# A change to a kernel

A Trainium2 kernel in Tile for eight cores. Each change is traced through the code before it is run; then its result is given, and at the end why.

## The reference

~~~python
import jax, jax.numpy as jnp
from jax import lax
import numpy as np
D_MODEL = 1024
BATCH = 1
SEQ = 1024
DEPTH = 1
MEM_LEN = 256
GLA_HEADS = 4
GLA_DK = 64
GLA_DV = 128
GLA_RANK = 16
GLA_TAU = 16.0
GLA_CHUNK = 64
GLA_QK = GLA_HEADS * GLA_DK
GLA_V = GLA_HEADS * GLA_DV
FOX_HEADS = 4
FOX_HD = 128
FOX_W = FOX_HEADS * FOX_HD
FOX_BLOCK = 128
MEM_HEADS = 4
MEM_HD = 128
MEM_W = MEM_HEADS * MEM_HD
N_BRANCH = 3
BRANCH_W = 512
D_FF = -(-8 * D_MODEL // (3 * 256)) * 256
EPS = 1e-6
IN_SIZES = (GLA_QK, GLA_QK, GLA_V, GLA_V, GLA_RANK,
            FOX_W, FOX_W, FOX_W, FOX_HEADS,
            MEM_W,
            N_BRANCH * D_MODEL)
IN_WIDTH = sum(IN_SIZES)
IN_OFFSETS = tuple(int(o) for o in np.cumsum(IN_SIZES)[:-1])
kernel_name = "hybrid_gla_fox_mem_parallel_trunk"
def _rmsnorm(x, g):
    xf = x.astype(jnp.float32)
    y = xf * lax.rsqrt(jnp.mean(xf * xf, axis=-1, keepdims=True) + EPS)
    return (y * g.astype(jnp.float32)).astype(x.dtype)
def _heads(t, n):
    b, s, w = t.shape
    return t.reshape(b, s, n, w // n).transpose(0, 2, 1, 3)
def _merge(t):
    b, h, s, d = t.shape
    return t.transpose(0, 2, 1, 3).reshape(b, s, h * d)
def _gla(q, k, v, log_a):
    out_dtype = v.dtype
    b, h, s, dk = q.shape
    dv = v.shape[-1]
    c = GLA_CHUNK
    n = s // c
    qc = (q.astype(jnp.float32) * (GLA_DK ** -0.5)).reshape(b, h, n, c, dk)
    kc = k.astype(jnp.float32).reshape(b, h, n, c, dk)
    vc = v.astype(jnp.float32).reshape(b, h, n, c, dv)
    cum = jnp.cumsum(log_a.astype(jnp.float32).reshape(b, h, n, c, dk), axis=-2)
    cum_last = cum[..., -1:, :]
    q_in = qc * jnp.exp(cum)
    k_in = kc * jnp.exp(-cum)
    k_out = kc * jnp.exp(cum_last - cum)
    tril = jnp.tril(jnp.ones((c, c), dtype=bool))
    attn = jnp.where(tril, jnp.einsum('bhncd,bhnsd->bhncs', q_in, k_in), 0.0)
    o_intra = jnp.einsum('bhncs,bhnsv->bhncv', attn, vc)
    chunk_state = jnp.einsum('bhncd,bhncv->bhndv', k_out, vc)
    decay = jnp.exp(cum_last[..., 0, :])
    def step(state, inp):
        d, cs = inp
        return d[..., None] * state + cs, state
    _, s_in = lax.scan(step, jnp.zeros((b, h, dk, dv), jnp.float32),
                       (jnp.moveaxis(decay, 2, 0), jnp.moveaxis(chunk_state, 2, 0)))
    s_in = jnp.moveaxis(s_in, 0, 2)
    o_inter = jnp.einsum('bhncd,bhndv->bhncv', q_in, s_in)
    return (o_intra + o_inter).reshape(b, h, s, dv).astype(out_dtype)
def _fox(q, k, v, log_f):
    b, h, s, hd = q.shape
    nb = s // FOX_BLOCK
    scale = hd ** -0.5
    cum = jnp.cumsum(log_f, axis=-1)
    qb = jnp.moveaxis(q.reshape(b, h, nb, FOX_BLOCK, hd), 2, 0)
    cb = jnp.moveaxis(cum.reshape(b, h, nb, FOX_BLOCK), 2, 0)
    starts = jnp.arange(nb, dtype=jnp.int32) * FOX_BLOCK
    kpos = jnp.arange(s, dtype=jnp.int32)
    def block(args):
        q_i, c_i, i0 = args
        logits = (jnp.einsum('bhqd,bhkd->bhqk', q_i, k).astype(jnp.float32) * scale
                  + c_i[..., None] - cum[:, :, None, :])
        qpos = i0 + jnp.arange(FOX_BLOCK, dtype=jnp.int32)
        mask = kpos[None, :] <= qpos[:, None]
        p = jax.nn.softmax(jnp.where(mask, logits, -jnp.inf), axis=-1)
        return jnp.einsum('bhqk,bhkd->bhqd', p.astype(v.dtype), v)
    out = lax.map(block, (qb, cb, starts))
    return jnp.moveaxis(out, 0, 2).reshape(b, h, s, hd)
def _cross(q, k, v):
    logits = jnp.einsum('bhqd,bhkd->bhqk', q, k).astype(jnp.float32) * (q.shape[-1] ** -0.5)
    p = jax.nn.softmax(logits, axis=-1)
    return jnp.einsum('bhqk,bhkd->bhqd', p.astype(v.dtype), v)
def setup_float32(seed: int = 0) -> dict:
    key = jax.random.key(0)
    ks = jax.random.split(key, 24)
    L, D = DEPTH, D_MODEL
    def nrm(k, shape, scale):
        return jax.random.normal(k, shape, jnp.float32) * scale
    def gain(k, shape):
        return 1.0 + 0.02 * jax.random.normal(k, shape, jnp.float32)
    return {
        "x": nrm(ks[0], (BATCH, SEQ, D), 1.0),
        "mem": nrm(ks[1], (BATCH, MEM_LEN, D), 1.0),
        "g_mix": gain(ks[2], (L, D)),
        "w_in": nrm(ks[3], (L, D, IN_WIDTH), D ** -0.5),
        "w_gla_a2": nrm(ks[4], (L, GLA_RANK, GLA_QK), GLA_RANK ** -0.5),
        "b_gla_a": nrm(ks[5], (L, GLA_QK), 0.1),
        "g_gla_out": gain(ks[6], (L, GLA_V)),
        "b_fox_f": nrm(ks[7], (L, FOX_HEADS), 0.1),
        "g_fox_q": gain(ks[8], (L, FOX_HD)),
        "g_fox_k": gain(ks[9], (L, FOX_HD)),
        "g_mem": gain(ks[10], (L, D)),
        "w_mem_kv": nrm(ks[11], (L, D, 2 * MEM_W), D ** -0.5),
        "g_mem_q": gain(ks[12], (L, MEM_HD)),
        "g_mem_k": gain(ks[13], (L, MEM_HD)),
        "b_gate": nrm(ks[14], (L, N_BRANCH * D), 0.1),
        "w_branch": nrm(ks[15], (L, N_BRANCH, BRANCH_W, D), BRANCH_W ** -0.5),
        "w_out": nrm(ks[16], (L, D, D), D ** -0.5),
        "g_ffn": gain(ks[17], (L, D)),
        "w_ffn_gate": nrm(ks[18], (L, D, D_FF), D ** -0.5),
        "w_ffn_up": nrm(ks[19], (L, D, D_FF), D ** -0.5),
        "w_ffn_down": nrm(ks[20], (L, D_FF, D), D_FF ** -0.5),
    }
def reference_float32(x, mem, g_mix, w_in, w_gla_a2, b_gla_a, g_gla_out, b_fox_f, g_fox_q, g_fox_k,
              g_mem, w_mem_kv, g_mem_q, g_mem_k, b_gate, w_branch, w_out,
              g_ffn, w_ffn_gate, w_ffn_up, w_ffn_down):
    for l in range(DEPTH):
        h = _rmsnorm(x, g_mix[l])
        proj = h @ w_in[l]
        (gq, gk, gv, gg, ga1, fq, fk, fv, ff, mq, bg) = jnp.split(proj, IN_OFFSETS, axis=-1)
        log_a = jax.nn.log_sigmoid((ga1 @ w_gla_a2[l] + b_gla_a[l]).astype(jnp.float32)) / GLA_TAU
        o_gla = _gla(_heads(gq, GLA_HEADS), _heads(gk, GLA_HEADS), _heads(gv, GLA_HEADS),
                     _heads(log_a, GLA_HEADS))
        o_gla = _rmsnorm(o_gla, g_gla_out[l].reshape(GLA_HEADS, 1, GLA_DV))
        y_gla = _merge(o_gla) * jax.nn.silu(gg)
        log_f = jax.nn.log_sigmoid((ff + b_fox_f[l]).astype(jnp.float32)).transpose(0, 2, 1)
        o_fox = _fox(_rmsnorm(_heads(fq, FOX_HEADS), g_fox_q[l]),
                     _rmsnorm(_heads(fk, FOX_HEADS), g_fox_k[l]),
                     _heads(fv, FOX_HEADS), log_f)
        y_fox = _merge(o_fox)
        mkv = _rmsnorm(mem, g_mem[l]) @ w_mem_kv[l]
        mk, mv = jnp.split(mkv, 2, axis=-1)
        o_mem = _cross(_rmsnorm(_heads(mq, MEM_HEADS), g_mem_q[l]),
                       _rmsnorm(_heads(mk, MEM_HEADS), g_mem_k[l]),
                       _heads(mv, MEM_HEADS))
        y_mem = _merge(o_mem)
        gates = jax.nn.sigmoid(bg + b_gate[l])
        merged = None
        for i, y_b in enumerate((y_gla, y_fox, y_mem)):
            term = gates[..., i * D_MODEL:(i + 1) * D_MODEL] * (y_b @ w_branch[l, i])
            merged = term if merged is None else merged + term
        x = x + merged @ w_out[l]
        h2 = _rmsnorm(x, g_ffn[l])
        x = x + (jax.nn.silu(h2 @ w_ffn_gate[l]) * (h2 @ w_ffn_up[l])) @ w_ffn_down[l]
    return x
_drawn_inputs = setup_float32
def setup_float32(seed=0):
    import zlib
    import numpy as np
    out = dict(_drawn_inputs(seed))
    spreads = {}
    factors = {'g_mix': 3.068,
     'b_gla_a': 3.701,
     'g_gla_out': 8.0,
     'b_fox_f': 5.207,
     'g_fox_q': 8.0,
     'g_fox_k': 8.0,
     'g_mem': 8.0,
     'g_mem_q': 8.0,
     'g_mem_k': 8.0,
     'b_gate': 3.035,
     'g_ffn': 11.713}
    for name, (base, spread) in spreads.items():
        noise = np.random.default_rng([zlib.crc32(name.encode()), seed]).standard_normal(out[name].shape)
        drawn = base * np.exp(spread * noise) if base else spread * noise
        out[name] = __import__('jax').numpy.asarray(drawn.astype(out[name].dtype))
    for name, factor in factors.items():
        out[name] = (out[name] * factor).astype(out[name].dtype)
    return out
def setup_inputs():
    return {k: jnp.asarray(v).astype(jnp.bfloat16) for k, v in setup_float32(0).items()}
def reference(**inputs):
    out = reference_float32(**{k: v.astype(jnp.float32) for k, v in inputs.items()})
    return jax.tree.map(lambda v: v.astype(jnp.bfloat16), out)
~~~

## The kernel

This version passes the check below. Parts that the changes do not touch are left out, as marked.

~~~python
from contextlib import ExitStack
import numpy as np
import concourse.bass as bass
from concourse import mybir
from concourse.kernels.custom_comms.operand import get_peer_info
from concourse.libnrt import PhysicalAddress, logical_to_physical_core_id
F32 = mybir.dt.float32
BF = mybir.dt.bfloat16
ACT = mybir.ActivationFunctionType
ALU = mybir.AluOpType
AX = mybir.AxisListType
D = 1024
RG = [list(range(8))]
HD = 128
EPS = 1e-6
NEG = -1.0e30
HEADC = ("core_a", "core_b")
ALLC = ("core_a", "core_b", "hbm")
GQ, GK, GV, GG, GA, FQ, FK, FV, FF_, MQ, BG = 0, 256, 512, 1024, 1536, 1552, 2064, 2576, 3088, 3092, 3604
DFF = 2816
HID = DFF // 8
WPIPE = 3
def input_shard_spec():
    return {
        "w_gla_a2": (None, None, HEADC),
        "b_gla_a": (None, HEADC),
        "g_gla_out": (None, HEADC),
        "b_fox_f": (None, HEADC),
        "w_branch": (None, None, None, ALLC),
        "w_ffn_gate": (None, None, ALLC),
        "w_ffn_up": (None, None, ALLC),
    }
def peer(arm, rank):
    base = arm.logical - arm.logical % 8
    pa = PhysicalAddress.from_phys(logical_to_physical_core_id(base + rank, arm.node_id_4), node_id=arm.node_id_4)
    i = get_peer_info(arm.pa, pa)
    return dict(pid=i.peer_pid, routing_id=i.peer_routing_id, dma_engine_mask=i.peer_dma_mask)
def kernel(tc, ins, outs):
# ... lines 39 to 70 left out
    ):
        def bank(tag, bufs):
            def f(shape=(128, 512)):
                return ps.tile(list(shape), F32, name=tag, tag=tag, bufs=bufs)
            return f
        mm_ps, fx_ps, sm_ps, gp_ps = bank("mm", 2), bank("fx", 2), bank("sm", 1), bank("gp", 1)
        def swap_halves(dst, src, ns):
            with tc.collective(replica_groups=RG, shared_outs=[dst], sems=1, alternate_barrier_sems=True) as cc:
                (recv,) = cc.sems
                for arm in tc.SwitchCoreId([mybir.EngineType.Pool], n=128):
                    cc.remote_dma(dst, src, remote_sem=recv, **peer(arm, arm.logical % 8 ^ 1))
                cc.wait_inc(recv, 16, acquire=[dst], expected_ns=ns)
        def tp_ps(shape=(128, 1024)):
            return ps.tile(list(shape), BF, name="tp", tag="tp", bufs=2)
        def warm(n, after):
            t = gp_ps()
            with tc.issue_after(after.ins):
                for _ in range(n):
                    nc.tensor.matmul(t[:], lhsT=idb, rhs=hT2[:, 0, 0, :], start=True, stop=True)
        k32 = pp.tile([128, 516], F32, name="k32")
        kbf = pp.tile([128, 384], BF, name="kbf")
# ... lines 92 to 94 left out
        idb, mqk, m01 = (kbf[:, n * 128:(n + 1) * 128] for n in range(3))
        ones32 = pp.tile([128, 128], F32, name="ones32")
        nc.gpsimd.memset(ones32[:], 1.0)
        oneb = pp.tile([128, 128], BF, name="oneb")
        nc.gpsimd.memset(oneb[:], 1.0)
        epsb = pp.tile([128, 1], F32, name="epsb")
        nc.gpsimd.memset(epsb[:], EPS)
        def rsqrt_act(dst, src):
            nc.scalar.activation(dst, src, ACT.Ln, bias=epsb[:])
            nc.scalar.activation(dst, dst, ACT.Exp, scale=-0.5)
        def rsqrt_dve(pool, dst, src):
            n = src.shape[1]
            xe = pool.tile([128, n], F32, name="nr_x", tag="nr_x", bufs=2)
            xh = pool.tile([128, n], F32, name="nr_h", tag="nr_h", bufs=2)
            t = pool.tile([128, n], F32, name="nr_t", tag="nr_t", bufs=2)
            I32 = mybir.dt.int32
            nc.vector.tensor_scalar(xe[:], src, EPS, None, ALU.add)
            nc.vector.tensor_scalar(xh[:], src, EPS, -0.5, ALU.add, ALU.mult)
            nc.vector.tensor_scalar(t[:].bitcast(I32), xe[:].bitcast(I32), 1, None, ALU.arith_shift_right)
            nc.vector.tensor_scalar(dst.bitcast(I32), t[:].bitcast(I32), -1.0, float(0x5F3759DF), ALU.mult, ALU.add)
            for _ in range(2):
                nc.vector.tensor_tensor(t[:], dst, dst, ALU.mult)
                nc.vector.tensor_tensor(t[:], t[:], xh[:], ALU.mult)
                nc.vector.scalar_tensor_tensor(dst, t[:], 1.5, dst, ALU.add, ALU.mult)
        wprev = []
        def wload(dst, src):
            d = nc.sync.dma_start(dst, src)
            wprev.append(d)
            if len(wprev) > WPIPE:
                tc.add_manual_dep(
                    d.ins, wprev[-1 - WPIPE].ins.name,
                    mybir.DependencyInfo(mybir.DependencyClass.Sync, mybir.DependencyReason.DATA),
                    reason="bound the loads in flight",
                )
            return d
        hT2 = pp.tile([128, 2, 8, 512], BF, name="hT")
        hT = hT2[:, 0]
        wgu = pp.tile([128, 2, 8, HID], BF, name="wgu")
        wg = pp.tile([128, 8, 384], BF, name="wg")
        wb = pp.tile([128, 12, 128], BF, name="wb")
        vecs = pp.tile([128, 32], F32, name="vecs")
        gqk = pp.tile([128, 2], F32, name="gqk")
        hbg = pp.tile([128, 3], F32, name="hbg")
        ms = pp.tile([128, 10], F32, name="ms")
        rs = pp.tile([128, 10], F32, name="rs")
        rsbc = pp.tile([128, 1024], BF, name="rsbc")
        late = ExitStack()
        with tc.sbuf_pool(name="yp", bufs=1, reuse_waits="tile") as yp, \
             tc.sbuf_pool(name="x2", bufs=1, reuse_waits="tile") as x2:
          with tc.sbuf_pool(name="x1", bufs=1, side="right") as xp:
            def xload(src, eng):
                t = xp.tile([128, D], BF, name="xt", tag="xt", bufs=6)
                eng.dma_start(t[:], src)
                return t
            xt_own = [xload(x[bass.ds(p * 512 + j * 128, 128), :], nc.sync) for j in range(4)]
            vrow = yp.tile([32, 128], BF, name="vrow")
            vmix = yp.tile([8, 128], BF, name="vmix")
            nc.scalar.dma_start(vmix[:], ins["g_mix"][0].rearrange("(k p) -> k p", p=128))
            bff_b = yp.tile([128, 1], BF, name="bff_b")
            nc.scalar.dma_start(bff_b[:], ins["b_fox_f"][:, :].to_broadcast([128, 1]))
            bff = yp.tile([128, 1], F32, name="bff")
# ... lines 156 to 161 left out
            wa2 = yp.tile([17, 64], BF, name="wa2")
            nc.gpsimd.dma_start(wa2[0:16, :], ins["w_gla_a2"][0])
            nc.gpsimd.dma_start(wa2[16:17, :], ins["b_gla_a"][:, :])
            whd = xp.tile([128, 8, 913], BF, name="whd")
            wsrc = w_in.rearrange("(k p) f -> p k f", p=128)
            def load_head(dst, off, n, mul):
                with nc.allow_non_contiguous_dma(reason="one forget-gate column"):
                    wload(whd[:, :, dst:dst + n], wsrc[:, :, bass.ds(h * mul + off, n)])
# ... lines 170 to 184 left out
            mvalid = yp.tile([128, 1], F32, name="mvalid")
            nc.sync.dma_start(mvalid[:], t32[:, bass.ds(p + 514, 1)])
            xt_mem = [xload(mem[j * 128:(j + 1) * 128, :], nc.sync) for j in range(2)]
            wkv = xp.tile([128, 8, 256], BF, name="wkv")
# ... lines 189 to 192 left out
            for b in (1, 2, 0):
                wload(wg4[:, :, b, :], wsrc[:, :, bass.ds(pid * 128 + BG + b * D, 128)])
            wload(wb[:], ins["w_branch"][0].rearrange("i (h p) n -> p (i h) n", p=128))
            gmix_t = pp.tile([128, 8], F32, name="gmix_t")
# ... lines 197 to 199 left out
            gmix, gmem, gffn = gmix_t[:], vecs[:, 8:16], vecs[:, 16:24]
            def gain_T(xt, dst, g):
                tp = tp_ps([128, 8, 128])
                for k in range(8):
                    nc.tensor.transpose(tp[:, k, :], xt[:, k * 128:(k + 1) * 128], idb)
                nc.vector.tensor_tensor(
                    dst[:, 0:5, :], tp[:, 0:5, :],
                    g[:, 0:5].unsqueeze(2).to_broadcast([128, 5, 128]), ALU.mult)
                for k in range(5, 8):
                    nc.scalar.activation(dst[:, k, :], tp[:, k, :], ACT.Copy, scale=g[:, k:k + 1])
            def mean_sq(xt, n):
                junk = xp.tile([128, D], BF, name="junk", tag="junk", bufs=2)
                if n % 2:
                    nc.scalar.activation(junk[:], xt[:], ACT.Square, scale=D ** -0.5, accum_out=ms[:, n:n + 1])
                else:
                    nc.vector.tensor_tensor_reduce(junk[:], xt[:], xt[:], 1.0 / D, 0.0, ALU.mult, ALU.add, ms[:, n:n + 1])
            kvo = yp.tile([128, 1040], BF, name="kvo")
            dge = yp.tile([128, 6, 128], BF, name="dge")
            def eps_diag(a, b, o):
                t = yp.tile([128, 4], F32, name="epc", tag="epc", bufs=2)
                nc.vector.tensor_scalar(t[:, 0:b - a], ms[:, a:b], EPS, EPS, ALU.add, ALU.mult)
                for n in range(b - a):
                    nc.vector.tensor_scalar(dge[:, o + n, :], idb, t[:, n:n + 1], None, ALU.mult)
# ... lines 223 to 228 left out
            pcc = pstack.enter_context(tc.collective(
                replica_groups=RG, shared_outs=[hT2[:, 1], kvo[:]], sems=2, alternate_barrier_sems=True))
            def to_partner(n, dst, src, ns):
                for arm in tc.SwitchCoreId([mybir.EngineType.Pool], n=128):
                    pcc.remote_dma(dst, src, remote_sem=pcc.sems[n], **peer(arm, arm.logical % 8 ^ 1))
                pcc.wait_inc(pcc.sems[n], 16, acquire=[dst], expected_ns=ns)
            to_partner(0, hT2[:, 1], hT2[:, 0], 8000)
            def proj_T(w, src, n, o, gain, hi, lo, sbank=None):
# ... lines 237 to 239 left out
                sq = xp.tile([128, 512], BF, name="sq", tag="sq", bufs=2)
# ... lines 241 to 245 left out
                r = xp.tile([128, 512], F32, name="rq", tag="rq", bufs=2)
# ... lines 247 to 250 left out
                else:
                    f = xp.tile([128, 512], F32, name="qf", tag="qf", bufs=1)
# ... lines 253 to 256 left out
            bun = yp.tile([128, 1040], BF, name="bun")
# ... lines 258 to 262 left out
            zf = yp.tile([128, 4], F32, name="zf")
# ... lines 264 to 276 left out
            zlf = yp.tile([128, 4], F32, name="zlf")
# ... lines 278 to 280 left out
            lf = yp.tile([128, 4], F32, name="lf")
            nc.vector.scalar_tensor_tensor(lf[:], zf[:], 0.0, zlf[:], ALU.min, ALU.subtract)
            lpre = yp.tile([128, 4], F32, name="lpre")
            lsuf = yp.tile([128, 4], F32, name="lsuf")
# ... lines 285 to 294 left out
            ncj = yp.tile([128, 4], F32, name="ncj")
            nc.vector.tensor_scalar(ncj[:], cps[:, 0, :], -1.0, None, ALU.mult)
            cown = yp.tile([128, 4, 3], BF, name="cown")
            def split3(dst, src):
                t = yp.tile([128, 4], F32, name="sp3", tag="sp3", bufs=2)
                s3 = src.unsqueeze(2)
                nc.vector.tensor_copy(dst[:, :, 0:1], s3)
                nc.vector.tensor_tensor(t[:].unsqueeze(2), s3, dst[:, :, 0:1], ALU.subtract)
                nc.vector.tensor_copy(dst[:, :, 1:2], t[:].unsqueeze(2))
                nc.vector.tensor_tensor(dst[:, :, 2:3], t[:].unsqueeze(2), dst[:, :, 1:2], ALU.subtract)
# ... lines 305 to 316 left out
            qT = yp.tile([128, 2, 512], BF, name="qT")
            mqT = yp.tile([128, 2, 512], BF, name="mqT")
            proj_T(whd[:, :, 128:256], hT, 512, 0, gqk[:, 0:1], qT[:, 0, :], qT[:, 1, :])
            memT = xp.tile([128, 8, 256], BF, name="memT")
# ... lines 321 to 325 left out
            dg2 = x2.tile([128, 8, 128], BF, name="dg", tag="dg", bufs=1)
# ... lines 327 to 334 left out
            p2 = yp.tile([128, 4, 400], F32, name="p2")
            gvb = yp.tile([128, 4, 144], BF, name="gvb")
# ... lines 337 to 343 left out
            mkT = yp.tile([128, 256], BF, name="mkT")
            last_ln = proj_T(wkv[:, :, 0:128], memT, 256, 4, None, mkT[:], None)
            mv = yp.tile([128, 2, 128], BF, name="mv")
# ... lines 347 to 354 left out
            coth = yp.tile([128, 4, 3], BF, name="coth")
            nc.vector.tensor_copy(coth[:], kvo[:, 1024:1036].rearrange("p (t c) -> p t c", t=4))
            nc.vector.tensor_scalar(coth[:, :, 0:1], coth[:, :, 0:1], mvalid[:], None, ALU.add)
            crow = yp.tile([3, 8, 128], BF, name="crow")
# ... lines 359 to 363 left out
            z = xp.tile([128, 4, 64], F32, name="z")
            gaT = xp.tile([32, 512], BF, name="gaT")
# ... lines 366 to 375 left out
            zl = xp.tile([128, 4, 64], F32, name="zl")
# ... lines 377 to 379 left out
            la = xp.tile([128, 4, 64], F32, name="la")
# ... lines 381 to 384 left out
            dec = yp.tile([64, 8], F32, name="dec")
# ... lines 386 to 390 left out
            e3 = xp.tile([128, 4, 64], F32, name="e3")
            e1 = xp.tile([128, 4, 64], F32, name="e1")
            e2 = xp.tile([128, 4, 64], F32, name="e2")
# ... lines 394 to 397 left out
            qi = yp.tile([128, 4, 64], BF, name="qi")
            ki = yp.tile([128, 4, 64], BF, name="ki")
            ko = yp.tile([128, 2, 4, 64], BF, name="ko")
# ... lines 401 to 405 left out
            S32 = yp.tile([64, 9, 128], F32, name="S32")
            dc = yp.tile([64, 8], F32, name="dc")
# ... lines 408 to 418 left out
            T_own = yp.tile([64, 128], BF, name="T_own")
            nc.vector.tensor_copy(T_own[:], S32[:, 8, :])
            T_oth = yp.tile([64, 128], BF, name="T_oth")
            swap_halves(T_oth[:], T_own[:], 4000)
# ... lines 423 to 426 left out
            ybuf = [x2.tile([128, 8, 512], BF, name=f"ybuf{b}") for b in range(3)]
            yT = yp.tile([128, 3, 512], BF, name="yT")
            ystack = ExitStack()
            ycc = ystack.enter_context(tc.collective(replica_groups=RG, shared_outs=[t[:] for t in ybuf], sems=3))
            def send_y(b):
                inc = ycc.remote_dma_broadcast_einops(ybuf[b][:], yT[:, b, :], remote_sem=ycc.sems[b],
                                                      repeat="R p f -> S p R f")
                ycc.wait_inc(ycc.sems[b], inc, acquire=[ybuf[b][:]])
            PT = x2.tile([128, 8, 512], BF, name="PT")
            def fox(j):
                w = (j + 1) * 128
                spo, spw = (fx_ps(), fx_ps()) if j % 2 == 0 else (mm_ps(), mm_ps())
                for q in range(2):
                    nc.tensor.matmul(spo[:], lhsT=qT[:, q, j * 128:(j + 1) * 128], rhs=kT_o, start=(q == 0), stop=False)
                nc.tensor.matmul(spo[:], lhsT=oneb[0:3, :], rhs=cr[:, 0:512], start=False, stop=True)
                for q in range(2):
                    nc.tensor.matmul(spw[:, 0:w], lhsT=qT[:, q, j * 128:(j + 1) * 128], rhs=kT_own[:, 0:w],
                                     start=(q == 0), stop=False, skip_group_check=True)
                nc.tensor.matmul(spw[:, 0:w], lhsT=oneb[0:3, :], rhs=cr[:, 512:512 + w], start=False, stop=False,
                                 skip_group_check=True)
                nc.tensor.matmul(spw[:, w - 128:w], lhsT=idb, rhs=mqk, start=False, stop=True, skip_group_check=True)
                st = yp.tile([128, 6], F32, name="st", tag="st", bufs=2)
                nc.vector.tensor_reduce(st[:, 0:1], spo[:], AX.X, ALU.max, negate=True)
                nc.vector.tensor_reduce(st[:, 1:2], spw[:, 0:w], AX.X, ALU.max, negate=True)
                nc.vector.tensor_tensor(st[:, 2:3], st[:, 0:1], st[:, 1:2], ALU.min)
                P = x2.tile([128, 1024], BF, name="P", tag="P", bufs=2)
                nc.scalar.activation(P[:, 0:512], spo[:], ACT.Exp, bias=st[:, 2:3], accum_out=st[:, 3:4])
                nc.scalar.activation(P[:, 512:512 + w], spw[:, 0:w], ACT.Exp, bias=st[:, 2:3], accum_out=st[:, 4:5])
                nc.vector.tensor_tensor(st[:, 5:6], st[:, 3:4], st[:, 4:5], ALU.add)
                nc.vector.reciprocal(st[:, 5:6], st[:, 5:6])
                nc.vector.tensor_scalar(P[:, 0:512 + w], P[:, 0:512 + w], st[:, 5:6], None, ALU.mult)
                tp = tp_ps([128, 8, 128])
                nk = 5 + j
                for t in range(nk):
                    nc.tensor.transpose(tp[:, t, :], P[:, t * 128:(t + 1) * 128], idb)
                nc.vector.tensor_copy(PT[:, 0:4, j * 128:(j + 1) * 128], tp[:, 0:4, :])
                nc.scalar.copy(PT[:, 4:nk, j * 128:(j + 1) * 128], tp[:, 4:nk, :])
# ... lines 464 to 477 left out
            qkT = yp.tile([64, 2, 4, 128], BF, name="qkT")
# ... lines 479 to 482 left out
            aT = yp.tile([128, 4, 128], BF, name="aT")
            nc.vector.tensor_tensor(aT[:], at[:], m01.unsqueeze(1).to_broadcast([128, 4, 128]), ALU.mult)
            S0 = yp.tile([64, 128], F32, name="S0")
            pf = yp.tile([128, 1], F32, name="pf")
            nc.vector.tensor_scalar(pf[:], mvalid[:], NEG / 2, None, ALU.is_gt)
            nc.vector.tensor_scalar(S0[:], T_oth[:], pf[0:64, :], None, ALU.mult)
            Sb = yp.tile([64, 8, 128], BF, name="Sb")
            nc.scalar.copy(Sb[:], S32[:, 0:8, :])
            Sd = x2.tile([64, 8, 128], BF, name="Sd", tag="dg", bufs=1)
            for n in range(8):
                nc.scalar.activation(Sd[:, n, :], S0[:], ACT.Copy, scale=dc[:, n:n + 1])
            gss = yp.tile([128, 4], F32, name="gss")
            po = sm_ps([128, 4, 128])
            for j in range(4):
                nc.tensor.matmul(po[:, j, :], lhsT=aT[:, j, :], rhs=gv[j], start=True, stop=False, skip_group_check=True)
                for b in range(2):
                    nc.tensor.matmul(po[b * 64:(b + 1) * 64, j, :], lhsT=qkT[:, 0, j, b * 64:(b + 1) * 64],
                                     rhs=Sb[:, 2 * j + b, :], start=False, stop=False, skip_group_check=True)
                    nc.tensor.matmul(po[b * 64:(b + 1) * 64, j, :], lhsT=qkT[:, 0, j, b * 64:(b + 1) * 64],
                                     rhs=Sd[:, 2 * j + b, :], start=False, stop=(b == 1), skip_group_check=True)
                junk = yp.tile([128, 128], BF, name="junkq", tag="junkq", bufs=2)
                nc.scalar.activation(junk[:], po[:, j, :], ACT.Square, scale=HD ** -0.5, accum_out=gss[:, j:j + 1])
            grs = yp.tile([128, 4], F32, name="grs")
            rsqrt_dve(yp, grs[:], gss[:])
            th = x2.tile([128, 4, 128], F32, name="th")
# ... lines 508 to 510 left out
            yg = x2.tile([128, 4, 128], BF, name="yg", tag="b1", bufs=1)
# ... lines 512 to 518 left out
            mmx = yp.tile([128, 4], F32, name="mmx")
            ml = yp.tile([128, 4], F32, name="ml")
            mP = yp.tile([128, 4, 256], BF, name="mP")
            for jj in range(2):
                msc = mm_ps([128, 2, 256])
                for j in range(2):
                    for q in range(2):
                        c0 = (2 * jj + j) * 128
                        nc.tensor.matmul(msc[:, j, :], lhsT=mqT[:, q, c0:c0 + 128], rhs=mkT[:], start=(q == 0), stop=(q == 1))
                nc.vector.tensor_reduce(mmx[:, 2 * jj:2 * jj + 2], msc[:], AX.X, ALU.max, negate=True)
                for j in range(2):
                    a = 2 * jj + j
                    nc.scalar.activation(mP[:, a, :], msc[:, j, :], ACT.Exp, bias=mmx[:, a:a + 1], accum_out=ml[:, a:a + 1])
            nc.vector.reciprocal(ml[:], ml[:])
            nc.vector.tensor_tensor(mP[:], mP[:], ml[:].unsqueeze(2).to_broadcast([128, 4, 256]), ALU.mult)
            mPT = yp.tile([128, 2, 4, 128], BF, name="mPT")
            tpp = tp_ps([128, 2, 4, 128])
            for b in range(2):
                for j in range(4):
                    nc.tensor.transpose(tpp[:, b, j, :], mP[:, j, b * 128:(b + 1) * 128], idb)
            nc.vector.tensor_copy(mPT[:], tpp[:])
            po = mm_ps()
            for b in range(2):
                nc.tensor.matmul(po[:], lhsT=mv[:, b, :], rhs=mPT[:, b].rearrange("p j q -> p (j q)"),
                                 start=(b == 0), stop=(b == 1))
            nc.scalar.copy(yT[:, 2, :], po[:])
            send_y(2)
          lp = late.enter_context(tc.sbuf_pool(name="lp", bufs=1, side="right", reuse_waits="tile"))
          if True:
            wout = lp.tile([128, 8, 1024], BF, name="wout")
            wd = [lp.tile([128, 8, 1024], BF, name=f"wd{b}") for b in range(3)]
# ... lines 550 to 562 left out
            gts = x2.tile([128, 3, 1024], BF, name="gts")
            for b in (1, 2, 0):
                for ph in range(2):
# ... lines 566 to 570 left out
                    gs = x2.tile([128, 512], F32, name="gs", tag="f2", bufs=2)
# ... lines 572 to 574 left out
            mT = lp.tile([128, 1024], BF, name="mT")
            acc = [lp.tile([128, 512], F32, name="acc", tag="acc", bufs=2) for _ in range(2)]
            for n_, b in enumerate((1, 2, 0)):
                for a in range(2):
# ... lines 579 to 585 left out
                    else:
                        t = x2.tile([128, 512], F32, name="gt", tag="f2", bufs=2)
# ... lines 588 to 590 left out
            mrec = pp.tile([128, 8, 128], BF, name="mrec")
            warm(8, bmm)
            with tc.collective(replica_groups=RG, shared_outs=[mrec[:]], sems=1) as cc:
                (recv,) = cc.sems
                inc = cc.remote_dma_broadcast_einops(
                    mrec[:], mT[:].rearrange("p (s r) -> p s r", s=8), remote_sem=recv, rearrange="R p S r -> S p R r")
                cc.wait_inc(recv, inc, acquire=[mrec[:]])
        with tc.sbuf_pool(name="zp", bufs=1, reuse_waits="tile") as zp_:
            xo = zp_.tile([128, D], BF, name="xo")
            nc.sync.dma_start(xo[:], x[bass.ds(pid * 128, 128), :])
            x1 = zp_.tile([128, D], F32, name="x1")
            ms3 = zp_.tile([128, 4], F32, name="ms3")
            ha = [zp_.tile([128, 8, 256], BF, name=f"h2a{c}") for c in range(4)]
            rsall = zp_.tile([128, 8, 128], BF, name="rsall")
# ... lines 605 to 608 left out
            for c in range(4):
# ... lines 610 to 613 left out
                x1b = zp_.tile([128, 256], BF, name="x1b", tag="x1b", bufs=2)
# ... lines 615 to 618 left out
                h2T = zp_.tile([128, 2, 128], BF, name="h2T", tag="h2T", bufs=4)
                nc.vector.tensor_tensor(h2T[:], tp[:], gffn[:, 2 * c:2 * c + 2].unsqueeze(2).to_broadcast([128, 2, 128]), ALU.mult)
                inc = hcc.remote_dma_broadcast_einops(ha[c][:], h2T[:].rearrange("p k r -> p (k r)"),
                                                      remote_sem=hcc.sems[c], repeat="R p f -> S p R f")
                hcc.wait_inc(hcc.sems[c], inc, acquire=[ha[c][:]])
                nc.vector.scalar_tensor_tensor(x1[:, cols], op[:], 0.5, xo[:, cols], ALU.mult, ALU.add)
                junk = zp_.tile([128, 256], BF, name="junkx", tag="junkx", bufs=2)
                nc.scalar.activation(junk[:], x1[:, cols], ACT.Square, scale=D ** -0.5, accum_out=ms3[:, c:c + 1])
            warm(12, tmm)
            mst = zp_.tile([128, 1], F32, name="mst")
            nc.vector.tensor_reduce(mst[:], ms3[:], AX.X, ALU.add)
            rs3 = zp_.tile([128, 1], F32, name="rs3")
            rsqrt_dve(zp_, rs3[:], mst[:])
            dg3 = zp_.tile([128, 128], BF, name="dg3")
# ... lines 633 to 635 left out
            rsrow = zp_.tile([128, 128], BF, name="rsrow")
            nc.vector.tensor_copy(rsrow[:], rp[:])
            inc = hcc.remote_dma_broadcast_einops(rsall[:], rsrow[:], remote_sem=hcc.sems[4], repeat="R p f -> S p R f")
            hcc.wait_inc(hcc.sems[4], inc, acquire=[rsall[:]])
            hstack.close()
            actT = [zp_.tile([128, 8, 128], BF, name=f"actT{b}") for b in range(3)]
            nc.gpsimd.memset(actT[2][96:128], 0.0)
            arec = [zp_.tile([128, 8, 128], BF, name=f"arec{b}") for b in range(3)]
            units = [(b, hf) for b in range(3) for hf in range(2)]
            acc_ps = {}
            def ffn_half(u, c):
                b, hf = u
                nq = 128 if b < 2 else HID - 256
                if c == 0:
                    mk = ((mm_ps, mm_ps), (fx_ps, fx_ps), (gp_ps, sm_ps))[units.index(u) % 3]
                    acc_ps[u] = (mk[0](), mk[1]())
                for w_ in range(2):
                    for k in range(2):
                        nc.tensor.matmul(acc_ps[u][w_][0:nq, :].rearrange("p (s r) -> p s r", s=4),
                                         lhsT=wgu[:, w_, 2 * c + k, b * 128:b * 128 + nq],
                                         rhs=h2a[c][:, 4 * hf:4 * hf + 4, k, :],
                                         start=(c == 0 and k == 0), stop=(c == 3 and k == 1))
            def ffn_out(u):
# ... lines 659 to 662 left out
                g1 = zp_.tile([128, 512], F32, name="g1", tag="g1", bufs=2)
                u1 = zp_.tile([128, 512], F32, name="u1", tag="u1", bufs=2)
                sl = zp_.tile([128, 512], F32, name="sl", tag="sl", bufs=2)
# ... lines 666 to 670 left out
                if hf == 1:
                    inc = acc_.remote_dma_broadcast_einops(arec[b][:], actT[b][:], remote_sem=acc_.sems[b],
                                                           rearrange="R p S r -> S p R r")
                    acc_.wait_inc(acc_.sems[b], inc, acquire=[arec[b][:]])
            astack = ExitStack()
            acc_ = astack.enter_context(tc.collective(replica_groups=RG, shared_outs=[t[:] for t in arec], sems=3))
# ... lines 677 to 689 left out
            def down(n, bs):
                c0, w = blocks[n]
                for b in bs:
                    nq = 128 if b < 2 else HID - 256
                    for r in range(8):
                        nc.tensor.matmul(dps_[n][:], lhsT=arec[b][0:nq, r, :], rhs=wd[b][0:nq, r, c0:c0 + w],
                                         start=(b == 0 and r == 0), stop=(b == 2 and r == 7))
            hflat = hT2[:].rearrange("p h k r -> p (h k r)")
            oall = [hflat[:, 7 * c0:7 * (c0 + w)].rearrange("p (r c) -> p r c", r=7) for c0, w in blocks]
            def emit(n):
                c0, w = blocks[n]
                ob = zp_.tile([128, 384], BF, name="ob", tag="ob", bufs=4)
# ... lines 702 to 728 left out
~~~

## The check

Each version is built for the chip and then run in the instruction-level simulator with its race detector on. The run must end, and the outputs must be finite and agree with the reference within bounds. A version can fail by a data race, a semaphore race, a deadlock, NaN or inf, wrong values, a read of memory that it has not written, or a refusal by the build. The simulator fills memory that was never written with NaN and refuses most reads of bytes that still belong to an earlier tile. Tile gives a tile its slot at its first write; tiles of one tag take their slots in the order in which the code first writes them, while other ready work may be reordered; a deadlock over slots is found when the kernel is built.

## Change 1, to the kernel above

~~~diff
--- before.py
+++ after.py
@@ -74,12 +74,6 @@
                 return ps.tile(list(shape), F32, name=tag, tag=tag, bufs=bufs)
             return f
         mm_ps, fx_ps, sm_ps, gp_ps = bank("mm", 2), bank("fx", 2), bank("sm", 1), bank("gp", 1)
-        def swap_halves(dst, src, ns):
-            with tc.collective(replica_groups=RG, shared_outs=[dst], sems=1, alternate_barrier_sems=True) as cc:
-                (recv,) = cc.sems
-                for arm in tc.SwitchCoreId([mybir.EngineType.Pool], n=128):
-                    cc.remote_dma(dst, src, remote_sem=recv, **peer(arm, arm.logical % 8 ^ 1))
-                cc.wait_inc(recv, 16, acquire=[dst], expected_ns=ns)
         def tp_ps(shape=(128, 1024)):
             return ps.tile(list(shape), BF, name="tp", tag="tp", bufs=2)
         def warm(n, after):
@@ -190,7 +184,7 @@
             wload(wkv[:, :, 0:128], msrc[:, :, bass.ds(h * 128, 128)])
             wload(wkv[:, :, 128:256], msrc[:, :, bass.ds(h * 128 + 512, 128)])
             wg4 = wg[:].rearrange("p k (i n) -> p k i n", i=3)
-            for b in (1, 2, 0):
+            for b in (2, 1, 0):
                 wload(wg4[:, :, b, :], wsrc[:, :, bass.ds(pid * 128 + BG + b * D, 128)])
             wload(wb[:], ins["w_branch"][0].rearrange("i (h p) n -> p (i h) n", p=128))
             gmix_t = pp.tile([128, 8], F32, name="gmix_t")
@@ -419,103 +413,21 @@
             T_own = yp.tile([64, 128], BF, name="T_own")
             nc.vector.tensor_copy(T_own[:], S32[:, 8, :])
             T_oth = yp.tile([64, 128], BF, name="T_oth")
-            swap_halves(T_oth[:], T_own[:], 4000)
+            ybuf = [x2.tile([128, 8, 512], BF, name=f"ybuf{b}") for b in range(3)]
+            ystack = ExitStack()
+            ycc = ystack.enter_context(tc.collective(replica_groups=RG, shared_outs=[t[:] for t in ybuf] + [T_oth[:]], sems=4))
+            for arm in tc.SwitchCoreId([mybir.EngineType.Pool], n=128):
+                ycc.remote_dma(T_oth[:], T_own[:], remote_sem=ycc.sems[3], **peer(arm, arm.logical % 8 ^ 1))
+            ycc.wait_inc(ycc.sems[3], 16, acquire=[T_oth[:]], expected_ns=4000)
             for n in range(7):
                 nc.vector.tensor_tensor(dc[:, n + 1:n + 2], dc[:, n:n + 1], dec[:, n:n + 1], ALU.mult)
             nc.vector.scalar_tensor_tensor(qi[:], p2[:, :, 0:64], 0.125, e1[:], ALU.mult, ALU.mult)
             nc.vector.tensor_tensor(ki[:], p2[:, :, 64:128], e2[:], ALU.mult)
-            ybuf = [x2.tile([128, 8, 512], BF, name=f"ybuf{b}") for b in range(3)]
             yT = yp.tile([128, 3, 512], BF, name="yT")
-            ystack = ExitStack()
-            ycc = ystack.enter_context(tc.collective(replica_groups=RG, shared_outs=[t[:] for t in ybuf], sems=3))
             def send_y(b):
                 inc = ycc.remote_dma_broadcast_einops(ybuf[b][:], yT[:, b, :], remote_sem=ycc.sems[b],
                                                       repeat="R p f -> S p R f")
                 ycc.wait_inc(ycc.sems[b], inc, acquire=[ybuf[b][:]])
-            PT = x2.tile([128, 8, 512], BF, name="PT")
-            def fox(j):
-                w = (j + 1) * 128
-                spo, spw = (fx_ps(), fx_ps()) if j % 2 == 0 else (mm_ps(), mm_ps())
-                for q in range(2):
-                    nc.tensor.matmul(spo[:], lhsT=qT[:, q, j * 128:(j + 1) * 128], rhs=kT_o, start=(q == 0), stop=False)
-                nc.tensor.matmul(spo[:], lhsT=oneb[0:3, :], rhs=cr[:, 0:512], start=False, stop=True)
-                for q in range(2):
-                    nc.tensor.matmul(spw[:, 0:w], lhsT=qT[:, q, j * 128:(j + 1) * 128], rhs=kT_own[:, 0:w],
-                                     start=(q == 0), stop=False, skip_group_check=True)
-                nc.tensor.matmul(spw[:, 0:w], lhsT=oneb[0:3, :], rhs=cr[:, 512:512 + w], start=False, stop=False,
-                                 skip_group_check=True)
-                nc.tensor.matmul(spw[:, w - 128:w], lhsT=idb, rhs=mqk, start=False, stop=True, skip_group_check=True)
-                st = yp.tile([128, 6], F32, name="st", tag="st", bufs=2)
-                nc.vector.tensor_reduce(st[:, 0:1], spo[:], AX.X, ALU.max, negate=True)
-                nc.vector.tensor_reduce(st[:, 1:2], spw[:, 0:w], AX.X, ALU.max, negate=True)
-                nc.vector.tensor_tensor(st[:, 2:3], st[:, 0:1], st[:, 1:2], ALU.min)
-                P = x2.tile([128, 1024], BF, name="P", tag="P", bufs=2)
-                nc.scalar.activation(P[:, 0:512], spo[:], ACT.Exp, bias=st[:, 2:3], accum_out=st[:, 3:4])
-                nc.scalar.activation(P[:, 512:512 + w], spw[:, 0:w], ACT.Exp, bias=st[:, 2:3], accum_out=st[:, 4:5])
-                nc.vector.tensor_tensor(st[:, 5:6], st[:, 3:4], st[:, 4:5], ALU.add)
-                nc.vector.reciprocal(st[:, 5:6], st[:, 5:6])
-                nc.vector.tensor_scalar(P[:, 0:512 + w], P[:, 0:512 + w], st[:, 5:6], None, ALU.mult)
-                tp = tp_ps([128, 8, 128])
-                nk = 5 + j
-                for t in range(nk):
-                    nc.tensor.transpose(tp[:, t, :], P[:, t * 128:(t + 1) * 128], idb)
-                nc.vector.tensor_copy(PT[:, 0:4, j * 128:(j + 1) * 128], tp[:, 0:4, :])
-                nc.scalar.copy(PT[:, 4:nk, j * 128:(j + 1) * 128], tp[:, 4:nk, :])
-            for j in range(4):
-                fox(j)
-            po = mm_ps()
-            for t in range(8):
-                q0 = 0 if t < 4 else (t - 4) * 128
-                vv = v_o[:, t, :] if t < 4 else v_own[:, t - 4, :]
-                nc.tensor.matmul(po[:, q0:512], lhsT=vv, rhs=PT[:, t, q0:512], start=(t == 0), stop=(t == 7),
-                                 skip_group_check=True)
-            nc.vector.tensor_copy(yT[:, 1, :], po[:])
-            send_y(1)
-            tpq = tp_ps([64, 2, 4, 128])
-            for j in range(4):
-                nc.tensor.transpose(tpq[:, 0, j, :], qi[:, j, :], idb)
-                nc.tensor.transpose(tpq[:, 1, j, :], ki[:, j, :], idb)
-            qkT = yp.tile([64, 2, 4, 128], BF, name="qkT")
-            nc.vector.tensor_copy(qkT[:], tpq[:])
-            at = sm_ps([128, 4, 128])
-            for j in range(4):
-                nc.tensor.matmul(at[:, j, :], lhsT=qkT[:, 1, j, :], rhs=qkT[:, 0, j, :], start=True, stop=True)
-            aT = yp.tile([128, 4, 128], BF, name="aT")
-            nc.vector.tensor_tensor(aT[:], at[:], m01.unsqueeze(1).to_broadcast([128, 4, 128]), ALU.mult)
-            S0 = yp.tile([64, 128], F32, name="S0")
-            pf = yp.tile([128, 1], F32, name="pf")
-            nc.vector.tensor_scalar(pf[:], mvalid[:], NEG / 2, None, ALU.is_gt)
-            nc.vector.tensor_scalar(S0[:], T_oth[:], pf[0:64, :], None, ALU.mult)
-            Sb = yp.tile([64, 8, 128], BF, name="Sb")
-            nc.scalar.copy(Sb[:], S32[:, 0:8, :])
-            Sd = x2.tile([64, 8, 128], BF, name="Sd", tag="dg", bufs=1)
-            for n in range(8):
-                nc.scalar.activation(Sd[:, n, :], S0[:], ACT.Copy, scale=dc[:, n:n + 1])
-            gss = yp.tile([128, 4], F32, name="gss")
-            po = sm_ps([128, 4, 128])
-            for j in range(4):
-                nc.tensor.matmul(po[:, j, :], lhsT=aT[:, j, :], rhs=gv[j], start=True, stop=False, skip_group_check=True)
-                for b in range(2):
-                    nc.tensor.matmul(po[b * 64:(b + 1) * 64, j, :], lhsT=qkT[:, 0, j, b * 64:(b + 1) * 64],
-                                     rhs=Sb[:, 2 * j + b, :], start=False, stop=False, skip_group_check=True)
-                    nc.tensor.matmul(po[b * 64:(b + 1) * 64, j, :], lhsT=qkT[:, 0, j, b * 64:(b + 1) * 64],
-                                     rhs=Sd[:, 2 * j + b, :], start=False, stop=(b == 1), skip_group_check=True)
-                junk = yp.tile([128, 128], BF, name="junkq", tag="junkq", bufs=2)
-                nc.scalar.activation(junk[:], po[:, j, :], ACT.Square, scale=HD ** -0.5, accum_out=gss[:, j:j + 1])
-            grs = yp.tile([128, 4], F32, name="grs")
-            rsqrt_dve(yp, grs[:], gss[:])
-            th = x2.tile([128, 4, 128], F32, name="th")
-            with tc.issue_after(last_ln.ins), tc.issue_after(last_ln2.ins):
-                nc.scalar.activation(th[:], p2[:, :, 272:400], ACT.Tanh, scale=0.5)
-            nc.vector.scalar_tensor_tensor(th[:], th[:], 1.0, p2[:, :, 272:400], ALU.add, ALU.mult)
-            yg = x2.tile([128, 4, 128], BF, name="yg", tag="b1", bufs=1)
-            for j in range(4):
-                nc.vector.scalar_tensor_tensor(yg[:, j, :], po[:, j, :], grs[:, j:j + 1], th[:, j, :], ALU.mult, ALU.mult)
-            tp = tp_ps([128, 512])
-            for j in range(4):
-                nc.tensor.transpose(tp[:, j * 128:(j + 1) * 128], yg[:, j, :], idb)
-            nc.vector.tensor_scalar(yT[:, 0, :], tp[:], vecs[:, 31:32], 0.5, ALU.mult, ALU.mult)
-            send_y(0)
             mmx = yp.tile([128, 4], F32, name="mmx")
             ml = yp.tile([128, 4], F32, name="ml")
             mP = yp.tile([128, 4, 256], BF, name="mP")
@@ -543,6 +455,91 @@
                                  start=(b == 0), stop=(b == 1))
             nc.scalar.copy(yT[:, 2, :], po[:])
             send_y(2)
+            PT = x2.tile([128, 8, 512], BF, name="PT")
+            def fox(j):
+                w = (j + 1) * 128
+                spo, spw = (mm_ps(), mm_ps()) if j == 2 else (fx_ps(), fx_ps())
+                for q in range(2):
+                    nc.tensor.matmul(spo[:], lhsT=qT[:, q, j * 128:(j + 1) * 128], rhs=kT_o, start=(q == 0), stop=False)
+                nc.tensor.matmul(spo[:], lhsT=oneb[0:3, :], rhs=cr[:, 0:512], start=False, stop=True)
+                for q in range(2):
+                    nc.tensor.matmul(spw[:, 0:w], lhsT=qT[:, q, j * 128:(j + 1) * 128], rhs=kT_own[:, 0:w],
+                                     start=(q == 0), stop=False, skip_group_check=True)
+                nc.tensor.matmul(spw[:, 0:w], lhsT=oneb[0:3, :], rhs=cr[:, 512:512 + w], start=False, stop=False,
+                                 skip_group_check=True)
+                nc.tensor.matmul(spw[:, w - 128:w], lhsT=idb, rhs=mqk, start=False, stop=True, skip_group_check=True)
+                st = yp.tile([128, 6], F32, name="st", tag="st", bufs=2)
+                nc.vector.tensor_reduce(st[:, 0:1], spo[:], AX.X, ALU.max, negate=True)
+                nc.vector.tensor_reduce(st[:, 1:2], spw[:, 0:w], AX.X, ALU.max, negate=True)
+                nc.vector.tensor_tensor(st[:, 2:3], st[:, 0:1], st[:, 1:2], ALU.min)
+                P = x2.tile([128, 1024], BF, name="P", tag="P", bufs=2)
+                nc.scalar.activation(P[:, 0:512], spo[:], ACT.Exp, bias=st[:, 2:3], accum_out=st[:, 3:4])
+                nc.scalar.activation(P[:, 512:512 + w], spw[:, 0:w], ACT.Exp, bias=st[:, 2:3], accum_out=st[:, 4:5])
+                nc.vector.tensor_tensor(st[:, 5:6], st[:, 3:4], st[:, 4:5], ALU.add)
+                nc.vector.reciprocal(st[:, 5:6], st[:, 5:6])
+                nc.vector.tensor_scalar(P[:, 0:512 + w], P[:, 0:512 + w], st[:, 5:6], None, ALU.mult)
+                tp = tp_ps([128, 8, 128])
+                nk = 5 + j
+                for t in range(nk):
+                    nc.tensor.transpose(tp[:, t, :], P[:, t * 128:(t + 1) * 128], idb)
+                nc.vector.tensor_copy(PT[:, 0:4, j * 128:(j + 1) * 128], tp[:, 0:4, :])
+                nc.scalar.copy(PT[:, 4:nk, j * 128:(j + 1) * 128], tp[:, 4:nk, :])
+            for j in range(4):
+                fox(j)
+            po = mm_ps()
+            for t in range(8):
+                q0 = 0 if t < 4 else (t - 4) * 128
+                vv = v_o[:, t, :] if t < 4 else v_own[:, t - 4, :]
+                nc.tensor.matmul(po[:, q0:512], lhsT=vv, rhs=PT[:, t, q0:512], start=(t == 0), stop=(t == 7),
+                                 skip_group_check=True)
+            nc.vector.tensor_copy(yT[:, 1, :], po[:])
+            send_y(1)
+            tpq = tp_ps([64, 2, 4, 128])
+            for j in range(4):
+                nc.tensor.transpose(tpq[:, 0, j, :], qi[:, j, :], idb)
+                nc.tensor.transpose(tpq[:, 1, j, :], ki[:, j, :], idb)
+            qkT = yp.tile([64, 2, 4, 128], BF, name="qkT")
+            nc.vector.tensor_copy(qkT[:], tpq[:])
+            at = sm_ps([128, 4, 128])
+            for j in range(4):
+                nc.tensor.matmul(at[:, j, :], lhsT=qkT[:, 1, j, :], rhs=qkT[:, 0, j, :], start=True, stop=True)
+            aT = yp.tile([128, 4, 128], BF, name="aT")
+            nc.vector.tensor_tensor(aT[:], at[:], m01.unsqueeze(1).to_broadcast([128, 4, 128]), ALU.mult)
+            qd = yp.tile([64, 4, 128], BF, name="qd")
+            nc.vector.tensor_tensor(qd[:].rearrange("p j (b r) -> p (j b) r", b=2),
+                                    qkT[:, 0].rearrange("p j (b r) -> p (j b) r", b=2),
+                                    dc[:].unsqueeze(2).to_broadcast([64, 8, 64]), ALU.mult)
+            Sb = yp.tile([64, 8, 128], BF, name="Sb")
+            nc.scalar.copy(Sb[:], S32[:, 0:8, :])
+            gss = yp.tile([128, 4], F32, name="gss")
+            po = sm_ps([128, 4, 128])
+            for j in range(4):
+                nc.tensor.matmul(po[:, j, :], lhsT=aT[:, j, :], rhs=gv[j], start=True, stop=False, skip_group_check=True)
+                for b in range(2):
+                    nc.tensor.matmul(po[b * 64:(b + 1) * 64, j, :], lhsT=qkT[:, 0, j, b * 64:(b + 1) * 64],
+                                     rhs=Sb[:, 2 * j + b, :], start=False, stop=False, skip_group_check=True)
+            S0 = yp.tile([64, 128], BF, name="S0")
+            pf = yp.tile([128, 1], F32, name="pf")
+            nc.vector.tensor_scalar(pf[:], mvalid[:], NEG / 2, None, ALU.is_gt)
+            nc.vector.tensor_scalar(S0[:], T_oth[:], pf[0:64, :], None, ALU.mult)
+            for j in range(4):
+                nc.tensor.matmul(po[:, j, :], lhsT=qd[:, j, :], rhs=S0[:], start=False, stop=True, skip_group_check=True)
+                junk = yp.tile([128, 128], BF, name="junkq", tag="junkq", bufs=2)
+                nc.scalar.activation(junk[:], po[:, j, :], ACT.Square, scale=HD ** -0.5, accum_out=gss[:, j:j + 1])
+            grs = yp.tile([128, 4], F32, name="grs")
+            rsqrt_dve(yp, grs[:], gss[:])
+            th = x2.tile([128, 4, 128], F32, name="th")
+            with tc.issue_after(last_ln.ins), tc.issue_after(last_ln2.ins):
+                nc.scalar.activation(th[:], p2[:, :, 272:400], ACT.Tanh, scale=0.5)
+            nc.vector.scalar_tensor_tensor(th[:], th[:], 1.0, p2[:, :, 272:400], ALU.add, ALU.mult)
+            yg = x2.tile([128, 4, 128], BF, name="yg", tag="b1", bufs=1)
+            for j in range(4):
+                nc.vector.scalar_tensor_tensor(yg[:, j, :], po[:, j, :], grs[:, j:j + 1], th[:, j, :], ALU.mult, ALU.mult)
+            tp = tp_ps([128, 512])
+            for j in range(4):
+                nc.tensor.transpose(tp[:, j * 128:(j + 1) * 128], yg[:, j, :], idb)
+            nc.vector.tensor_scalar(yT[:, 0, :], tp[:], vecs[:, 31:32], 0.5, ALU.mult, ALU.mult)
+            send_y(0)
           lp = late.enter_context(tc.sbuf_pool(name="lp", bufs=1, side="right", reuse_waits="tile"))
           if True:
             wout = lp.tile([128, 8, 1024], BF, name="wout")
@@ -561,7 +558,7 @@
             ystack.close()
             gate_banks = iter((gp_ps, gp_ps, gp_ps, fx_ps, gp_ps, fx_ps))
             gts = x2.tile([128, 3, 1024], BF, name="gts")
-            for b in (1, 2, 0):
+            for b in (2, 1, 0):
                 for ph in range(2):
                     half = p_s if ph == 0 else 1 - p_s
                     gp = next(gate_banks)()
@@ -574,7 +571,7 @@
                         nc.scalar.activation(gts[:, b, bass.ds(half * 512, 512)], gs[:], ACT.Tanh, bias=hbg[:, b:b + 1], scale=0.5)
             mT = lp.tile([128, 1024], BF, name="mT")
             acc = [lp.tile([128, 512], F32, name="acc", tag="acc", bufs=2) for _ in range(2)]
-            for n_, b in enumerate((1, 2, 0)):
+            for n_, b in enumerate((2, 1, 0)):
                 for a in range(2):
                     bp = mm_ps()
                     for hh in range(4):
~~~

### Trace

1. The diff, hunk by hunk.
 - `swap_halves` is deleted: one collective with one semaphore and `alternate_barrier_sems=True`.
 - The load order of `wg4` goes from (1, 2, 0) to (2, 1, 0), on the sync queue through `wload`.
 - `ybuf`, `ystack`, `ycc` move up; `ycc` gets `T_oth[:]` in `shared_outs` and `sems=4`; the partner exchange runs on `ycc.sems[3]`.
 - The memory branch moves ahead of fox and GLA; the send order becomes 2, 1, 0.
 - `fox` banks: `mm_ps` only for j == 2, else `fx_ps`.
 - GLA: `Sd` is removed; `qd` [64, 4, 128] BF is added; `S0` becomes BF; the inter-half term is one matmul per j.
 - The gate loop and merge loop go to (2, 1, 0).

2. Is `swap_halves` still called? Its only printed call was `swap_halves(T_oth[:], T_own[:], 4000)`, which the diff replaces. `to_partner` carries its own body with `pcc`. Left-out lines could hold a call, but none is shown.

3. The exchange on `ycc`. Write: `ycc.remote_dma(T_oth[:], T_own[:], remote_sem=ycc.sems[3], **peer(...))`; wait: `ycc.wait_inc(ycc.sems[3], 16, acquire=[T_oth[:]], expected_ns=4000)`. One peer sends one DMA, so sems[3] rises 0 to 16 and is waited for at 16. Indices 0 to 2 serve `send_y`, one broadcast each. No semaphore is shared between two transfers. `pcc` already carries two partner transfers on two semaphores in this form, and the collective's own kind, unlike `pcc`, lacks `alternate_barrier_sems`, exactly as `ycc` lacked it before.

4. Can a peer write `T_oth` before this core is ready? `shared_outs` lists `T_oth[:]`, so it falls under the same entry handshake as `ybuf`. `T_oth` is a `yp` tile with its own tag and bufs=1; no earlier use exists. `ybuf` is in `x2`, and its slot might overlie other `x2` tiles.

5. Are two collectives open at once? `pcc` is entered on `pstack`; where it closes is left out. Before, `swap_halves` opened and closed a collective before `ycc` opened; now `ycc` opens at that place. If `pstack` were still open there, `swap_halves` would have nested just the same. Nesting adds nothing new here.

6. Does `ycc` opening earlier make a deadlock? Its readiness needs `ybuf` slots. `x2` tiles written earlier: `dg2`, tag "dg", bufs=1. Other `x2` tags: "b1" (the printed one is `yg`; a sibling may stand in left-out lines), P, th, PT, gts, "f2". Each has its own tag and slots, and `ybuf0..2` have distinct names. So no slot of `ybuf` waits for a later reader. The pool has `reuse_waits="tile"`, which concerns memory shared with earlier pools; `x2` is opened before `xp` and lies beside it on the other side.

7. Tag "dg": formerly two tiles, `dg2` and `Sd`. Now only `dg2`. A removed second holder removes a wait and leaves the size at 8*128*2 = 2048 bytes for `dg2` ([128, 8, 128] BF), which was already the maximum. Nothing else read `Sd`; its two matmul uses are gone.

8. Space. `qd`: 4*128*2 = 1024 bytes per partition added in `yp`. `S0` goes from 512 to 256 bytes. Net about +768 bytes. The total is not formed here.

9. The memory branch ahead of fox. It reads `mqT`, `mkT`, `mv`, `idb`. `mkT` is written by `proj_T(wkv[:, :, 0:128], memT, 256, 4, None, mkT[:], None)`, before; `mv` is created in the same region with its writers in left-out lines 347 to 354. `mqT` is made beside `qT`; its projection lies in a left-out line. Could that line be 464 to 477, between fox and GLA? Those fourteen lines are shown by the diff context: `for j in range(4): fox(j)`, `po = mm_ps()`, the value matmuls, `yT[:, 1, :]`, `send_y(1)`, `tpq` and the transposes. None writes `mqT`. Lines 508 to 510 and 512 to 518 are likewise shown: tanh, `yg`, transposes, `send_y(0)`. So `mqT` is written before the removed `swap_halves` block or not at all, and the passing code reads it. The move is safe in data.

10. PSUM by tag, in code order. mm has 2 slots: `msc` jj=0, `msc` jj=1, `po` (memory), then fox j=2 takes two, then `po` (fox values). fx has 2: fox j=0 pair, j=1 pair, j=3 pair. Each pair's readers are the two reduces and the two Exp; all read only that pair and `st`. j=1 waits for the Exp of j=0, which do not wait on j=1. j=3 waits for j=1. The P tag with 2 slots: P of j=2 waits for the transposes of j=0; these need a tp slot. tp order: `tpp`, fox 0 to 3, `tpq`, `tp` of `yg`. Each is released by copies whose inputs are earlier. Is there a cycle? Every edge points backwards in code order, so none. `mm` `po` for the values waits for j=2's Exp, earlier.

11. Tag sm, bufs=1: `at`, then `po`. `at` is released by the `aT` multiply; `po`'s first matmul reads `aT`. Between the first and last write of `po`, TensorE work from other tags may come in; the `S0` wait holds `po` until the exchange arrives, which depends on `T_own`, not on `po`.

12. Accumulation in `po`. Bank: [128, 4, 128] F32 = 2048 bytes, one bank. j=0: `aT` matmul with start=True clears the bits of the whole bank over four quadrants and sets columns 0-127. Then `Sb` matmuls accumulate. j=1: start=True clears all bits of the bank, including columns 0-127, then sets 128-255. j=3's start leaves only columns 384-511 set. Now the second loop: j=0, `nc.tensor.matmul(po[:, j, :], lhsT=qd[:, j, :], rhs=S0[:], start=False, ...)` writes columns 0-127, whose bits j=1's start cleared.

13. Does it then overwrite? The PSUM page of the Trainium skill says that a `first_mm` matmul clears `has_written` over the whole 2 KiB bank on the quadrants it writes, and that a later one without it overwrites where the bit is clear, without an error. So for j=0, 1, 2 the intra-chunk and `Sb` terms are lost; only j=3 adds. In the old code every j finished its group before the next start, so nothing was lost.

14. May the order save it? The first loop's matmuls are issued before; could the scheduler put j=0's `qd` matmul ahead of j=1's start? `qd` of j=0 needs `S0`, hence the exchange; both are later in the code and the tile is the same bank. The exchange is probably in before fox ends, so readiness is possible, but code order puts the first loop's ready matmuls in front. An interleaving that suits all three j is not to be expected.

15. Effect size. Replaced values: on cores with p = 0, `pf` presumably masks `S0` to 0, so j=0 to 2 become 0 and `yg` is 0 there; on the other half only the inter-half term remains. The row norm with gain 8 rescales, so the GLA branch is plainly wrong in three quarters of the rows. It stays finite: `rsqrt_dve` adds EPS to the mean.

16. The remaining places. `qd`'s multiply has `qkT[:, 0]` viewed as [64, 8, 64] and `dc` [64, 8] broadcast; chunk index 2j+b matches `dc[:, n]`; both inputs start at partition 0. Matmul K=64, `qd[:, j, :]` [64, 128] against `S0` BF [64, 128]: legal, both bf16. The gate banks' iterator gives six entries for six trips; merge handling by `n_` uses position, and `wg4` slots are indexed by b.

17. Weighing: step 13's lost partial sums are met on every plain schedule; no race, hang or refusal was found in printed lines, and `skip_group_check=True` mutes a group check. The forecast is finite outputs beyond the bounds.

Verdict before the run: it gives wrong values (chance of passing: 5 in 100).

### Result

The version gave wrong values.

~~~text
AssertionError: relative error 1.069108e+00 > 2e-2
assert 1.069107566083209 < 0.02
~~~

## Trying a fix

Steps 12 and 13 found this fault. The relative error 1.069108e+00 against the bound 2e-2 fits `po` losing columns of j=0 to 2. One bank-wide clear must precede all groups, so only j=0 may start; the late `S0` loop stays. No other printed bank has it.

~~~diff
--- before.py
+++ after.py
@@ -515,5 +515,5 @@
             po = sm_ps([128, 4, 128])
             for j in range(4):
-                nc.tensor.matmul(po[:, j, :], lhsT=aT[:, j, :], rhs=gv[j], start=True, stop=False, skip_group_check=True)
+                nc.tensor.matmul(po[:, j, :], lhsT=aT[:, j, :], rhs=gv[j], start=(j == 0), stop=False, skip_group_check=True)
                 for b in range(2):
                     nc.tensor.matmul(po[b * 64:(b + 1) * 64, j, :], lhsT=qkT[:, 0, j, b * 64:(b + 1) * 64],
~~~

The j=0 matmul clears the bank on all four quadrants. For j=1 to 3 the first write finds clear bits and overwrites; `Sb` and `qd` then find set bits and add. The patch leans on j=0 standing first in the TensorE queue, as code order gives. It adds no tile and no wait. A wrong value hidden in the reordered branches or gates is the remaining risk, and a small one. Chance of passing: 90 in 100.

The patched version passed the check.

The pass confirms that one start, at j=0, keeps the sums; the patched version was not run on a chip. The patch cures the fault and keeps the moved exchange, the new order and the late `S0` loop. It gives up no printed part of the change. Every group now depends on j=0's matmul standing first in the TensorE queue. The try's "must" is stricter than the rule: on trn2 a VectorE memset of `po` to zero, with no start on any of its matmuls, would also keep the sums. The other hunks passed together and were not tested alone.

## Why change 1 failed

The rule, from the Trainium skill's PSUM page, is that a first matmul clears the written-bits of the whole 2 KiB bank on the quadrants it writes and leaves the data; a later matmul without that flag overwrites where the bit is clear.

Before the change, each j finished all its matmuls before the next start, so a cleared bit met no later add. By the same page a chip would also give wrong numbers without an error (not run).

The trace in hindsight. Steps 12 and 13 decided it, and they hold. Step 7 miscounts the uses of `Sd`: the old code reads it in one matmul statement, which runs eight times (twice for each j), not in two uses. Its point, that no printed reader of `Sd` is left, holds.

Step 14 says that `S0` and the exchange are both later in the code. Only `S0` is: the exchange is issued on `ycc` before the memory branch, well ahead of the first `po` loop. The result settles the step's doubt: no lucky order saved the sums. It bears out step 15's plainly wrong but finite values; how they split over the cores was not shown.

Steps 3, 4, 5, 6 and 9 rested partly on left-out lines or on builder behaviour (the second partner transfer of `pcc`, the close of `pstack`, other `x2` tiles, the writers of `mqT` and `mv`). Step 17's remark on `skip_group_check=True` is a guess. The patched version keeps the moved exchange, the new order and `qd`, and passes, so none of these open points hid a fault that the check finds.

To carry over. When a change leaves several accumulation groups open at once in one PSUM bank, as by splitting them over two loops, list every `start=True` between a group's first and last matmul: on trn2 each one clears the written-bits of the whole bank on the quadrants it writes.
